# A change to a kernel

A Trainium2 kernel in Tile for eight cores. Each change is traced through the code before it is run; then its result is given, and at the end why.

## The inputs

From the reference program:

~~~python
D_MODEL = 1024
BATCH = 1
SEQ = 512
DEPTH = 1
GRID_W = 64
CTX_LEN = 256
RET_W = D_MODEL // 2
RET_HEADS = 4
RET_HEAD_DIM = RET_W // RET_HEADS
RET_CHUNK = 128
ROPE_BASE = 10000.0
ROPE_FREQS = RET_HEAD_DIM // 4
FNET_W = D_MODEL // 4
FNET_GROUPS = 4
FNET_GROUP_DIM = FNET_W // FNET_GROUPS
GMLP_W = D_MODEL // 4
GMLP_GROUPS = 4
GMLP_GROUP_DIM = GMLP_W // GMLP_GROUPS
GMLP_CHUNK = 128
N_BRANCH = 3
D_FF = 4 * D_MODEL
EPS = 1e-6
IN_W = 4 * RET_W + FNET_W + 2 * GMLP_W + N_BRANCH * D_MODEL
IN_SPLITS = (RET_W, 2 * RET_W, 3 * RET_W, 4 * RET_W, 4 * RET_W + FNET_W,
             4 * RET_W + FNET_W + GMLP_W, 4 * RET_W + FNET_W + 2 * GMLP_W)
kernel_name = "hybrid_retention_fourier_sgu_prefix_dit"
_first_inputs = setup_float32
_narrow_inputs = setup_float32
~~~

The reference program's inputs, by name, type and shape, before any split over the cores:

~~~text
x: bfloat16 [1, 512, 1024]
c: bfloat16 [1, 1024]
ctx: bfloat16 [1, 256, 1024]
c_ctx: bfloat16 [1024]
w_mod: bfloat16 [1, 1024, 6144]
b_mod: bfloat16 [1, 6144]
g_pre_mix: bfloat16 [1, 1024]
g_post_mix: bfloat16 [1, 1024]
g_pre_mlp: bfloat16 [1, 1024]
g_post_mlp: bfloat16 [1, 1024]
w_in: bfloat16 [1, 1024, 5888]
ret_decay_logit: bfloat16 [1, 2, 4]
sgu_w_s: bfloat16 [1, 4, 128, 128]
sgu_b_s: bfloat16 [1, 4, 128]
sgu_norm: bfloat16 [1, 256]
w_branch_a: bfloat16 [1, 512, 1024]
w_branch_b: bfloat16 [1, 256, 1024]
w_branch_c: bfloat16 [1, 256, 1024]
w_out: bfloat16 [1, 1024, 1024]
w_up: bfloat16 [1, 1024, 4096]
w_down: bfloat16 [1, 4096, 1024]
~~~

## The kernel

This version passes the check below. Parts that the changes do not touch are left out, as marked.

~~~python
import numpy as np
import ml_dtypes
from concourse import mybir
import concourse.bass as bass
from concourse.masks import make_identity
from concourse.libnrt import PhysicalAddress, get_dma_mask_from_physical, logical_to_physical_core_id
from concourse.kernels.custom_comms.operand import DstId, remote_transfer
BF = mybir.dt.bfloat16
F32 = mybir.dt.float32
ACT = mybir.ActivationFunctionType
ALU = mybir.AluOpType
AX = mybir.AxisListType
C8 = ("core_a", "core_b", "hbm")
GROUPS = [list(range(8))]
EPS = 1e-6
def input_shard_spec():
    ab = ("core_b", "hbm")
    return {
        "x": (None, "core_a", None),
        "ctx": (None, "core_a", None),
        "c": (None, C8),
        "c_ctx": (C8,),
# ... lines 23 to 34 left out
def _tables():
# ... lines 36 to 66 left out
    for pp in range(2):
# ... lines 68 to 73 left out
    rope = rope.astype(ml_dtypes.bfloat16)
    return rope, shared[:, 144:400].astype(ml_dtypes.bfloat16), per.astype(ml_dtypes.bfloat16), sel.astype(ml_dtypes.bfloat16)
def kernel(tc, ins, outs):
    nc = tc.nc
    V, S, P, T, Y = nc.vector, nc.scalar, nc.gpsimd, nc.tensor, nc.sync
# ... lines 79 to 84 left out
    with ExitStack() as es:
# ... lines 86 to 88 left out
        def sb(shape, dt, name, tag=None):
            return pool.tile(shape, dt, name=name, tag=tag or name)
        cnt = [0]
        def bank(shape=(128, 512), dt=F32):
            cnt[0] += 1
            return psp.tile(list(shape), dt, name=f"bk{cnt[0]}", tag="bk")
        def after(later, earlier, reason="pace"):
            tc.add_manual_dep(later.ins, earlier.ins.name,
                              mybir.DependencyInfo(mybir.DependencyClass.Sync, mybir.DependencyReason.DATA), reason=reason)
        R1 = sb([128, 8, 32], F32, "R1")
        R2 = sb([128, 8, 32], F32, "R2")
        G = sb([128, 4, 512], BF, "G")
        RX = sb([128, 2, 512], BF, "RX")
        RC = sb([128, 2, 384], BF, "RC")
        RY = [[sb([128, 4, 128], BF, f"RY{a}{i}") for i in range(2)] for a in range(2)]
        H = [[sb([128, 8, 128], BF, f"H{a}{i}") for i in range(2)] for a in range(2)]
        RV = [[sb([128, 8, 128], BF, f"RV{a}{i}") for i in range(2 - a)] for a in range(2)]
        RVh = [sb([128, 8, 64], BF, f"RVh{i}") for i in range(2)]
        OG = [sb([128, 8, 256], BF, f"OG{i}") for i in range(2)]
        cc = es.enter_context(tc.collective(
            replica_groups=GROUPS, sems=20,
            shared_outs=[R1[:], R2[:], G[:], RX[:], RC[:]] + [t[:] for z in (RY, H, RV) for w in z for t in w] + [o[:] for o in OG + RVh]))
        sems = list(cc.sems)
        def gather(dst, src):
            s = sems.pop(0)
            inc = cc.remote_dma_broadcast_einops(dst, src, remote_sem=s, repeat="R p f -> S p R f")
            cc.wait_inc(s, inc, acquire=[dst])
        def p2p(groups, arrived=None):
            used = [None if callable(g) else sems.pop(0) for g in groups]
            for arm in tc.SwitchCoreId([mybir.EngineType.Pool], n=256):
                me = arm.logical % 8
                here = int(arm) % 128
                for g, sem in zip(groups, used):
                    writes, engines = g[:2]
                    todo = []
                    for to, src, dst in writes(me):
                        there = logical_to_physical_core_id(arm.logical - me + to, arm.node_id_4, trn_type="TRN2")
                        todo.append((get_dma_mask_from_physical(here, there), there, src, dst))
                    todo.sort(key=lambda w: w[0].bit_count())
                    taken, out = 0, []
                    for mask, there, src, dst in todo:
                        free = mask & ~taken
                        mine = sum(1 << e for e in [e for e in range(16) if free >> e & 1][:engines])
                        assert mine.bit_count() == engines
                        taken |= mine
                        pa = PhysicalAddress.from_phys(there)
                        out.append(remote_transfer(dst_ids=[DstId(rid=pa.rid, pnc=pa.pnc)], dma_engine_mask=mine,
                                                   remote_sem=sem.sem, src=src, dst=dst))
                    cc.remote_dma_fused(out)
                    if arrived is not None:
                        arrived(sem, me)
            if arrived is None:
                for g, sem in zip(groups, used):
                    cc.wait_inc(sem, g[2], acquire=[g[3]])
        def pair(dst, src):
            return lambda me: [(to, src, dst[:, me // 4]) for to in (me % 4, me % 4 + 4)], 8, 16, dst[:]
        def quad(dst, src):
            return lambda me: [(me - me % 4 + to, src(to), dst[:, me % 4]) for to in range(4)], 4, 16, dst[:]
        def a2a(dst, src):
            s = sems.pop(0)
            inc = cc.remote_dma_broadcast_einops(dst, src, remote_sem=s, rearrange="R p S f -> S p R f")
            cc.wait_inc(s, inc, acquire=[dst])
        cT = sb([128, 2], BF, "cT")
        xs = sb([128, 2, 1024], BF, "xs")
        cs = sb([128, 1, 1024], BF, "cs")
# ... lines 154 to 173 left out
        S.dma_start(out=wm[:, 0:1024], in_=ins["w_mod"][0, :, 0:1024])
        Y.dma_start(out=cT[:, 1:2], in_=ins["c_ctx"][:].rearrange("(p o) -> p o", o=1))
        S.dma_start(out=wm[:, 1024:2048], in_=ins["w_mod"][0, :, 1024:2048])
# ... lines 177 to 183 left out
        q_ = []
        def load(out, in_, dep=None, big=True):
            d = Y.dma_start(out=out, in_=in_)
            if dep is not None:
                after(d, dep)
            elif big and len(q_) >= 2:
                after(d, q_[-2])
            if big:
                q_.append(d)
            return d
        base_b = sb([128, 1], BF, "base_b")
        Y.dma_start(out=base_b[:], in_=per_d[bass.ds(half_, 1), :, 776:777].rearrange("o p f -> p (o f)"))
        ident = sb([128, 128], BF, "ident")
        make_identity(nc, ident[:])
        vrow1 = sb([24, 128], BF, "vrow1")
        vrow2 = sb([56, 128], BF, "vrow2")
        bm = ins["b_mod"][0].rearrange("(j p) -> j p", p=128)
        P.dma_start(out=vrow1[0:16, :], in_=bm[0:16, :])
        P.dma_start(out=vrow1[16:24, :], in_=ins["g_pre_mix"][0].rearrange("(j p) -> j p", p=128))
        lgt = sb([128, 2], BF, "lgt")
        ws = sb([128, 128], BF, "ws")
# ... lines 205 to 207 left out
        def loads(first):
            load(wk[:], win[:, :, bass.ds(hh * 128 + 512, 128)], dep=first)
            load(wv[:], win[:, :, bass.ds(hh * 128 + 1024, 128)])
            load(rope[:], rope_d[bass.ds(half_, 1)].rearrange("o p f -> p (o f)"), big=False)
            load(sh[:], shared_d[:], big=False)
            load(wq[:], win[:, :, bass.ds(hh * 128, 128)])
            load(wfuv[:, :, 0, :], win[:, :, bass.ds(hh * 64 + 2048, 64)], big=False)
            load(wfuv[:, :, 1, :], win[:, :, bass.ds(hh * 64 + 2304, 64)])
            load(wfuv[:, :, 2, :], win[:, :, bass.ds(hh * 64 + 2560, 64)], big=False)
            load(wg[:], win[:, :, bass.ds(hh * 128 + 1536, 128)])
            load(wgt[0][:], win[:, :, bass.ds(hh * 256 + 2816, 256)])
            load(ws[:], ins["sgu_w_s"][0, 0], big=False)
            load(gnr[:], ins["sgu_norm"][:].broadcast_to([128, 64]), big=False)
            load(bsc[:], ins["sgu_b_s"][0, 0].rearrange("(p o) -> p o", o=1), big=False)
# ... lines 222 to 234 left out
        def loads3(first):
            load(wm[:, 4096:6144], ins["w_mod"][0, :, 4096:6144], dep=first)
            load(wo[:], ins["w_out"][0].rearrange("(k p) n -> p k n", p=128))
            load(wup[:, 0:4], wupv[:, 0:4])
        P.dma_start(out=lgt[:], in_=ins["ret_decay_logit"][0].rearrange("a b -> b a").broadcast_to([128, 2]))
        iot = sb([128, 640], F32, "iot", "iot_a")
        P.iota(iot[:], pattern=[[1, 640]], base=-384, channel_multiplier=-1, allow_small_or_imprecise_dtypes=True)
        wu = sb([128, 512], BF, "wu")
        V.memset(wu[:], 0.0)
        epst = sb([128, 1], F32, "epst")
        V.memset(epst[:], EPS)
        one_d = sb([128, 128], BF, "one_d")
        V.memset(one_d[:], 1.0 / 1024.0)
# ... lines 248 to 250 left out
        V.memset(ones[:], 1.0)
        def rsq(out, in_, bias=None):
            if bias is None:
                S.activation(out=out, in_=in_, func=ACT.Ln)
            else:
                S.activation(out=out, in_=in_, func=ACT.Ln, bias=bias)
            S.activation(out=out, in_=out, func=ACT.Exp, scale=-0.5)
        WB = [bank()]
        def warm(n, w=512):
            for _ in range(n):
                T.matmul(WB[0][:, 0:w], lhsT=wu[:, 0:128], rhs=wu[:, 0:w], start=True, stop=True)
        ce = sb([128, 2], F32, "ce")
        cb = sb([128, 2], BF, "cb")
        s1 = sb([128, 32], F32, "s1")
        sA = sb([128, 6], F32, "sA")
        sB = sb([128, 6], F32, "sB")
        rr = sb([128, 6], F32, "rr")
        junk = sb([128, 512], BF, "junk")
        junk2 = sb([128, 512], BF, "junk2")
        def src(t):
            return xs[:, t, :] if t < 2 else cs[:, 0, :]
        def squares(t):
            S.activation(out=junk[:], in_=src(t)[:, 0:512], func=ACT.Square, scale=1.0 / 32.0, accum_out=sA[:, t:t + 1])
            V.scalar_tensor_tensor(out=junk2[:], in0=src(t)[:, 512:1024], scalar=1.0 / 1024.0, in1=src(t)[:, 512:1024],
                                   op0=ALU.mult, op1=ALU.mult, accum_out=sB[:, t:t + 1])
        def rnorm(t):
            c = slice(t, t + 1)
            V.scalar_tensor_tensor(out=sA[:, c], in0=sA[:, c], scalar=EPS, in1=sB[:, c], op0=ALU.add, op1=ALU.add)
            S.activation(out=rr[:, c], in_=sA[:, c], func=ACT.Ln)
            S.activation(out=rr[:, c], in_=rr[:, c], func=ACT.Exp, scale=-0.5)
        dgr = sb([128, 128], BF, "dgr")
        def scale_t(t, a, eng=1):
            d = src(t)[:, a * 512:a * 512 + 512]
            if eng:
                return V.tensor_scalar(out=d, in0=d, scalar1=rr[:, t:t + 1], scalar2=None, op0=ALU.mult)
            return S.activation(out=d, in_=d, func=ACT.Copy, scale=rr[:, t:t + 1])
        def trans(t):
            for k in range(8):
                T.transpose(xb[k // 3][:, k % 3, t * 128:t * 128 + 128], src(t)[:, k * 128:k * 128 + 128], ident[:])
        def stat(t0, t1):
            V.scalar_tensor_tensor(out=sA[:, t0:t1], in0=sA[:, t0:t1], scalar=EPS, in1=sB[:, t0:t1], op0=ALU.add, op1=ALU.add)
        lx = sb([128, 2], F32, "lx")
        la = sb([128, 2], F32, "la")
        lg = sb([128, 2], F32, "lg")
        basef = sb([128, 1], F32, "basef")
        warm(7)
        S.activation(out=ce[:], in_=cT[:], func=ACT.Exp, scale=-1.0)
        V.tensor_scalar(out=ce[:], in0=ce[:], scalar1=1.0, scalar2=None, op0=ALU.add)
        V.reciprocal(out=ce[:], in_=ce[:])
        V.tensor_tensor(out=cb[:], in0=cT[:], in1=ce[:], op=ALU.mult)
        pv = bank([128, 64])
        pm = pv[:, 0:32].rearrange("p (a b) -> p a b", b=2)
        for j in range(16):
            T.matmul(pm[:, j, :], lhsT=wm[:, j * 128:j * 128 + 128], rhs=cb[:], start=True, stop=True)
        loads(S.copy(out=s1[:], in_=pv[:, 0:32]))
        gather(R1[:], s1[:])
        P.tensor_copy(out=basef[:], in_=base_b[:])
        P.tensor_scalar(out=lg[:], in0=lgt[:], scalar1=0.0, scalar2=None, op0=ALU.min)
        P.tensor_scalar(out=lx[:], in0=lg[:], scalar1=2.0, scalar2=None, op0=ALU.mult)
        P.tensor_tensor(out=lx[:], in0=lx[:], in1=lgt[:], op=ALU.subtract)
        squares(0)
        squares(1)
        stat(0, 2)
        warm(4)
        T.matmul(pv[:, 32:56], lhsT=vrow1[:], rhs=ident[0:24, 0:24], start=True, stop=True)
        vT = sb([128, 80], F32, "vT")
        S.copy(out=vT[:, 0:24], in_=pv[:, 32:56])
        rsq(rr[:, 0:2], sA[:, 0:2])
        m1 = sb([128, 32], F32, "m1")
        m1v = m1[:].rearrange("p (a b) -> p a b", b=2)
        scale_t(1, 1, 0)
        S.activation(out=la[:], in_=lx[:], func=ACT.Exp)
        S.activation(out=la[:], in_=la[:], func=ACT.Ln, bias=1.0)
        squares(2)
        scale_t(0, 0)
        scale_t(0, 1)
        scale_t(1, 0)
        V.tensor_reduce(out=m1[:], in_=R1[:].rearrange("p r f -> p f r"), axis=AX.X, op=ALU.add)
        V.tensor_tensor(out=m1v, in0=m1v, in1=vT[:, 0:16].unsqueeze(2).broadcast_to([128, 16, 2]), op=ALU.add)
        V.scalar_tensor_tensor(out=m1v[:, 8:16, :], in0=m1v[:, 8:16, :], scalar=1.0,
                               in1=vT[:, 16:24].unsqueeze(2).broadcast_to([128, 8, 2]), op0=ALU.add, op1=ALU.mult)
        stat(2, 3)
        xb = [bank([128, 3, 256], BF), bank([128, 3, 256], BF), bank([128, 2, 256], BF)]
        warm(4)
        trans(0)
        trans(1)
        warm(3)
        rsq(rr[:, 2:3], sA[:, 2:3])
        hT = sb([128, 8, 256], BF, "hT")
        hcT = sb([128, 8, 128], BF, "hcT")
        nlg = sb([128, 1], F32, "nlg")
        bf_ = sb([128, 1], F32, "bf_")
        bb_ = sb([128, 1], F32, "bb_")
        c2 = sb([128, 1], F32, "c2")
        c3 = sb([128, 1], F32, "c3")
        P.tensor_tensor(out=lg[:], in0=lg[:], in1=la[:], op=ALU.subtract)
        P.tensor_scalar(out=nlg[:], in0=lg[:, 1:2], scalar1=-1.0, scalar2=None, op0=ALU.mult)
        P.tensor_scalar(out=bf_[:], in0=basef[:], scalar1=256.0, scalar2=lg[:, 0:1], op0=ALU.add, op1=ALU.mult)
        P.tensor_scalar(out=bb_[:], in0=basef[:], scalar1=-512.0, scalar2=nlg[:], op0=ALU.add, op1=ALU.mult)
        P.tensor_tensor(out=c2[:], in0=basef[:], in1=nlg[:], op=ALU.mult)
        P.tensor_scalar(out=c3[:], in0=basef[:], scalar1=lg[:, 0:1], scalar2=c2[:], op0=ALU.mult, op1=ALU.subtract)
        ms1 = sb([128, 640], F32, "ms1", "z0")
        P.tensor_scalar(out=ms1[:], in0=iot[:], scalar1=lg[:, 0:1], scalar2=c3[:], op0=ALU.mult, op1=ALU.add)
        ms2 = sb([128, 640], F32, "ms2", "z1")
        def modul(dst, srcp, k, b, eng):
            if eng:
                V.tensor_scalar(out=dst, in0=srcp, scalar1=m1v[:, 8 + k, b:b + 1], scalar2=m1v[:, k, b:b + 1], op0=ALU.mult, op1=ALU.add)
            else:
                S.activation(out=dst, in_=srcp, func=ACT.Identity, scale=m1v[:, 8 + k, b:b + 1], bias=m1v[:, k, b:b + 1])
        KC = (3, 0, 4, 5, 1, 6, 2, 7)
        def hmod(k):
            modul(hT[:, k, :], xb[k // 3][:, k % 3, :], k, 0, k >= 3)
        for k in KC[:5]:
            hmod(k)
        V.tensor_scalar(out=dgr[:], in0=ident[:], scalar1=rr[:, 2:3], scalar2=None, op0=ALU.mult)
        for k in KC[5:]:
            hmod(k)
        V.scalar_tensor_tensor(out=ms2[:], in0=iot[:], scalar=nlg[:], in1=ms1[:], op0=ALU.mult, op1=ALU.min)
        KT = bank([128, 256])
        VB = bank([128, 2, 128])
        for k in KC:
            T.matmul(KT[:], lhsT=wk[:, k, :], rhs=hT[:, k, :], start=(k == 3), stop=(k == 7))
        CK = (4, 0, 5, 1, 6, 2, 7, 3)
        cbk = [bank([128, 4, 128]) for _ in range(2)]
        for k in CK:
            T.matmul(cbk[k // 4][:, k % 4, :], lhsT=src(2)[:, k * 128:k * 128 + 128], rhs=dgr[:], start=True, stop=True)
        def vproj(t):
            for k in KC:
                T.matmul(VB[:, t, :], lhsT=hT[:, k, t * 128:t * 128 + 128], rhs=wv[:, k, :], start=(k == 3), stop=(k == 7))
        def hcmod(k):
            modul(hcT[:, k, :], cbk[k // 4][:, k % 4, :], k, 1, k >= 4)
        KX = sb([128, 512], BF, "KX")
        CX = sb([128, 384], BF, "CX")
        M = sb([128, 640], BF, "M")
        MC = sb([128, 384], BF, "MC")
        E1 = sb([128, 384], BF, "E1")
        E2 = sb([128, 384], BF, "E2")
        DK = 128.0 ** -0.5
# ... lines 389 to 391 left out
        ks = sb([128, 256], BF, "ks")
        S.activation(out=ks[:], in_=KT[:], func=ACT.Copy, scale=DK)
        kr = sb([128, 256], BF, "kr")
        kt = sb([128, 256], BF, "kt")
        RK = bank([128, 256])
        T.matmul(RK[:], lhsT=rot, rhs=ks[:], start=True, stop=True)
        vproj(0)
        vproj(1)
        for k in (0, 1, 2, 3):
            hcmod(k)
        V.tensor_tensor(out=kr[:], in0=ks[:], in1=cosf, op=ALU.mult)
        hcmod(4)
        V.tensor_tensor(out=kt[:], in0=RK[:], in1=sinf, op=ALU.mult)
        V.tensor_tensor(out=KX[:, 0:256], in0=kr[:], in1=kt[:], op=ALU.add)
        for k in (5, 6, 7):
            hcmod(k)
        kxw = S.copy(out=KX[:, 256:512], in_=VB[:].rearrange("p t n -> p (t n)"))
        p2p([pair(RX, KX[:])])
        QB = bank([128, 256])
        for k in range(8):
            T.matmul(QB[:], lhsT=wq[:, k, :], rhs=hT[:, k, :], start=(k == 0), stop=(k == 7))
        qs = sb([128, 256], BF, "qs")
        S.copy(out=qs[:], in_=QB[:])
        CB = bank([128, 2, 128])
        for k in CK:
            T.matmul(CB[:, 0, :], lhsT=wk[:, k, :], rhs=hcT[:, k, :], start=(k == 4), stop=(k == 3))
        for k in CK:
            T.matmul(CB[:, 1, :], lhsT=hcT[:, k, :], rhs=wv[:, k, :], start=(k == 4), stop=(k == 3))
        RQ = bank([128, 256])
        T.matmul(RQ[:], lhsT=rot, rhs=qs[:], start=True, stop=True)
        FB = bank([128, 2, 64])
        for t in range(2):
            for k in range(8):
                T.matmul(FB[:, t, :], lhsT=hT[:, k, t * 128:t * 128 + 128], rhs=wfuv[:, k, 0, :], start=(k == 0), stop=(k == 7))
        qr = sb([128, 256], BF, "qr")
        qt = sb([128, 256], BF, "qt")
        S.activation(out=E1[:], in_=iot[:, 256:640], func=ACT.Exp, scale=lg[:, 0:1], bias=bf_[:])
        V.tensor_tensor(out=qr[:], in0=qs[:], in1=cosf, op=ALU.mult)
        fxw = V.tensor_copy(out=CX[:, 256:384], in_=FB[:].rearrange("p t n -> p (t n)"))
        S.activation(out=CX[:, 0:128], in_=CB[:, 0, :], func=ACT.Copy, scale=DK)
        cxw = S.copy(out=CX[:, 128:256], in_=CB[:, 1, :])
        p2p([pair(RC, CX[:])])
        loads1(fxw)
        V.tensor_tensor(out=qt[:], in0=RQ[:], in1=sinf, op=ALU.mult)
        V.tensor_tensor(out=qr[:], in0=qr[:], in1=qt[:], op=ALU.add)
        S.activation(out=M[:], in_=ms2[:], func=ACT.Exp, bias=c2[:])
        S.activation(out=E2[:], in_=iot[:, 256:640], func=ACT.Exp, scale=nlg[:], bias=bb_[:])
        P.tensor_tensor(out=MC[:], in0=E1[:], in1=E2[:], op=ALU.add)
        UB = bank([128, 256])
        def uproj(c):
            for k in range(8):
                T.matmul(UB[:, 128 * c:128 + 128 * c], lhsT=hT[:, k, c * 128:c * 128 + 128],
                         rhs=wfuv[:, k, 1:3, :].rearrange("p b n -> p (b n)"), start=(k == 0), stop=(k == 7))
        uproj(0)
# ... lines 446 to 448 left out
        GC = 2.0 * 0.7978845608028654
        V.tensor_scalar(out=ux[:], in0=UB[:], scalar1=-8.0, scalar2=None, op0=ALU.max)
        V.scalar_tensor_tensor(out=uvg[:], in0=ux[:], scalar=GC * 0.044715, in1=ux[:], op0=ALU.mult, op1=ALU.mult)
        V.scalar_tensor_tensor(out=uvg[:], in0=uvg[:], scalar=GC, in1=ux[:], op0=ALU.add, op1=ALU.mult)
        pr = sb([128, 6, 256], BF, "pr")
        def scores(j2):
            b = bank([128, 2, 256])
            for jj in range(2):
                lhs = RX[:, j2, jj * 128:jj * 128 + 128] if j2 < 2 else RC[:, jj, 0:128]
                T.matmul(b[:, jj, :], lhsT=lhs, rhs=qr[:], start=True, stop=True)
            return b
        def masked(j2, b):
            for jj in range(2):
                j = 2 * j2 + jj
                mk = M[:, 384 - 128 * j:640 - 128 * j] if j < 4 else MC[:, 128 - 128 * (j - 4):384 - 128 * (j - 4)]
                V.tensor_tensor(out=pr[:, j, :], in0=b[:, jj, :], in1=mk, op=ALU.mult)
        b0 = scores(0)
        b1 = scores(1)
        b2 = scores(2)
        UG = bank([128, 256])
        for k in range(8):
            T.matmul(UG[:], lhsT=wg[:, k, :], rhs=hT[:, k, :], start=(k == 0), stop=(k == 7))
        wst = sb([128, 128], BF, "wst")
        bw = bank([128, 128], BF)
        T.transpose(bw[:], ws[:], ident[:])
        th = sb([128, 256], F32, "th")
        gx = sb([128, 256], F32, "gx")
        b0s = sb([128, 2, 256], BF, "b0s")
        S.copy(out=b0s[:], in_=b0[:])
        S.activation(out=uvg[:], in_=uvg[:], func=ACT.Exp, scale=-1.0)
        S.activation(out=uvg[:], in_=uvg[:], func=ACT.Ln, bias=1.0)
        S.activation(out=uvg[:], in_=uvg[:], func=ACT.Exp, scale=-1.0)
        masked(1, b1)
        masked(2, b2)
        V.tensor_scalar(out=gx[:], in0=UG[:], scalar1=-40.0, scalar2=None, op0=ALU.max)
        S.copy(out=wst[:], in_=bw[:])
        V.tensor_tensor(out=uvg[:], in0=uvg[:], in1=ux[:], op=ALU.mult)
        uv = uvg[:].rearrange("p (c x n) -> p c x n", c=2, x=2)
        sv = sb([128, 2], F32, "sv")
        for c in range(2):
            V.scalar_tensor_tensor(out=junk2[:, 0:64], in0=uv[:, c, 1, :], scalar=1.0 / 64.0, in1=uv[:, c, 1, :],
                                   op0=ALU.mult, op1=ALU.mult, accum_out=sv[:, c:c + 1])
        S.activation(out=th[:], in_=gx[:], func=ACT.Exp, scale=-1.0)
        S.activation(out=th[:], in_=th[:], func=ACT.Ln, bias=1.0)
        rsq(sv[:], sv[:], epst[:])
        GB_, GZ, GS = {}, {}, {}
        def gate_mm(i, a):
            b = GB_[i, a] = bank([128, 2, 128])
            for m in range(2):
                for k in range(8):
                    T.matmul(b[:, m, :], lhsT=wgt[i][:, k, m * 128:m * 128 + 128],
                             rhs=hT[:, k, :].rearrange("p (h a t) -> p a h t", h=4, a=2)[:, a], start=(k == 0), stop=(k == 7))
        def gate_clamp(i, a):
            z = GZ[i, a] = sb([128, 2, 128], F32, f"gz{i}{a}")
            V.tensor_scalar(out=z[:], in0=GB_[i, a][:], scalar1=-40.0, scalar2=None, op0=ALU.max)
        def gate_act(which):
            for w in which:
                S.activation(out=GZ[w][:], in_=GZ[w][:], func=ACT.Exp, scale=-1.0)
            for w in which:
                S.activation(out=GZ[w][:], in_=GZ[w][:], func=ACT.Ln, bias=1.0)
            for w in which:
                GS[w] = sb([128, 2, 128], BF, f"gs{w[0]}{w[1]}")
                S.activation(out=GS[w][:], in_=GZ[w][:], func=ACT.Exp, scale=-1.0)
        gate_mm(0, 0)
        fsv = RC[:, :, 256:384].rearrange("p f (t n) -> p f t n", t=2)
        fe = sb([128, 2, 64], F32, "fe")
        fd = sb([128, 2, 64], BF, "fd")
# ... lines 516 to 521 left out
        P.tensor_tensor(out=fe[:], in0=fsv[:, 0], in1=fsv[:, 1], op=ALU.add)
        P.tensor_tensor(out=fd[:], in0=fsv[:, 0], in1=fsv[:, 1], op=ALU.subtract)
        P.tensor_tensor(out=f02[:, 0, :], in0=fe[:, 0, :], in1=fe[:, 1, :], op=ALU.add)
        P.tensor_tensor(out=f02[:, 1, :], in0=fe[:, 0, :], in1=fe[:, 1, :], op=ALU.subtract)
# ... lines 526 to 528 left out
        P.tensor_copy(out=bscf[:], in_=bsc[:])
        OT = bank([128, 256])
        for j in (2, 3, 4, 5, 0, 1):
            T.matmul(OT[:], lhsT=RX[:, j // 2, 256 + (j % 2) * 128:384 + (j % 2) * 128] if j < 4 else RC[:, j - 4, 128:256], rhs=pr[:, j, :], start=(j == 2), stop=(j == 1))
        pk = sb([128, 512], BF, "pk")
        FP = bank([64, 4, 128])
        T.matmul(FP[:, 1, :], lhsT=fd[:, 0, :], rhs=per[:, 128:256], start=True, stop=False)
        T.matmul(FP[:, 1, :], lhsT=fd[:, 1, :], rhs=per[:, 512:640], start=False, stop=True)
        T.matmul(FP[:, 3, :], lhsT=fd[:, 0, :], rhs=per[:, 384:512], start=True, stop=False)
        T.matmul(FP[:, 3, :], lhsT=fd[:, 1, :], rhs=per[:, 640:768], start=False, stop=True)
        T.matmul(FP[:, 0, :], lhsT=f02[:, 0, :], rhs=per[:, 0:128], start=True, stop=True)
        T.matmul(FP[:, 2, :], lhsT=f02[:, 1, :], rhs=per[:, 256:384], start=True, stop=True)
        osq = sb([128, 256], BF, "osq")
        S.activation(out=osq[:], in_=OT[:], func=ACT.Square)
        MS = bank([128, 256])
        T.matmul(MS[:], lhsT=one_h[:], rhs=osq[:], start=True, stop=True)
        fp = sb([64, 4, 128], BF, "fp")
        S.copy(out=fp[:], in_=FP[:])
        S.activation(out=th[:], in_=th[:], func=ACT.Exp, scale=-1.0)
        ro = sb([128, 256], F32, "ro")
        S.activation(out=ro[:], in_=MS[:], func=ACT.Ln, bias=epst[:])
        S.activation(out=ro[:], in_=ro[:], func=ACT.Exp, scale=-0.5)
        SG = bank([128, 2, 64])
        for c in range(2):
            T.matmul(SG[:, c, :], lhsT=wst[:], rhs=vn[:, c, :], start=True, stop=True)
        gate_mm(1, 0)
        ST = bank([128, 256], BF)
        for c in range(2):
            V.scalar_tensor_tensor(out=su[:, c, :], in0=SG[:, c, :], scalar=bscf[:], in1=uv[:, c, 0, :], op0=ALU.add, op1=ALU.mult)
            T.transpose(ST[64:128, c * 128:c * 128 + 128], su[:, c, :], ident[:])
        FO = bank([64, 4, 64])
        T.matmul(FO[:], lhsT=sh[0:64, 128:192], rhs=fp[:, :, 0:64], start=True, stop=False)
        T.matmul(FO[:], lhsT=sh[0:64, 192:256], rhs=fp[:, :, 64:128], start=False, stop=True)
        V.tensor_tensor(out=gx[:], in0=gx[:], in1=th[:], op=ALU.mult)
        V.tensor_tensor(out=gx[:], in0=OT[:], in1=gx[:], op=ALU.mult)
        V.tensor_copy(out=pk[64:128, 256:512], in_=ST[64:128, :])
        S.copy(out=pk[0:64, 256:512].rearrange("p (j r) -> p r j", r=4), in_=FO[:])
        pkw = V.tensor_tensor(out=pk[:, 0:256], in0=gx[:], in1=ro[:], op=ALU.mult)
        p2p([quad(G, lambda to: pk[:])])
        loads3(pkw)
        J = sb([128, 4, 32], F32, "J")
        for g in range(2):
            P.tensor_tensor(out=J[:, g, :], in0=ident[:, 64 * g:64 * g + 32], in1=ident[:, 64 * g + 32:64 * g + 64], op=ALU.add)
        P.tensor_tensor(out=J[:, 0, :], in0=J[:, 0, :], in1=J[:, 1, :], op=ALU.add)
        for g in range(1, 4):
            P.tensor_copy(out=J[:, g, :], in_=J[:, 0, :])
        gate_clamp(1, 0)
# ... lines 576 to 592 left out
        BM = {}
        def branches(a):
            BA, BB, BC = BM[a] = bank([128, 2, 128]), bank([128, 2, 128]), bank([128, 2, 128])
            def tok(ap):
                return ap.rearrange("p (h a t) -> p a h t", h=4, a=2)[:, a]
            for m in range(2):
                mm = slice(m * 128, m * 128 + 128)
                for h in range(4):
                    T.matmul(BB[:, m, :], lhsT=wbc[0:64, h, mm], rhs=tok(G[0:64, h, 256:512]), start=(h == 0), stop=(h == 3))
                    T.matmul(BC[:, m, :], lhsT=wbc[64:128, h, mm], rhs=tok(G[64:128, h, 256:512]), start=(h == 0), stop=(h == 3))
            for m in range(2):
                mm = slice(m * 128, m * 128 + 128)
                for h in range(4):
                    T.matmul(BA[:, m, :], lhsT=wa[:, h, mm], rhs=tok(G[:, h, 0:256]), start=(h == 0), stop=(h == 3))
        def merge(a):
            BA, BB, BC = BM[a]
            V.tensor_tensor(out=mb[a][:], in0=BB[:], in1=GS[1, a][:], op=ALU.mult)
            V.tensor_tensor(out=mc[a][:], in0=BC[:], in1=GS[2, a][:], op=ALU.mult)
            V.tensor_tensor(out=mb[a][:], in0=mb[a][:], in1=mc[a][:], op=ALU.add)
            V.tensor_tensor(out=ma[a][:], in0=BA[:], in1=GS[0, a][:], op=ALU.mult)
            V.tensor_tensor(out=mg[a][:], in0=mb[a][:], in1=ma[a][:], op=ALU.add)
# ... lines 614 to 619 left out
        S.copy(out=s2[:], in_=pm2[:, 0:32])
        S.copy(out=vT[:, 24:80], in_=pm2[:, 64:120])
        gather(R2[:], s2[:])
        def yx(a, pp):
            return quad(RY[a][pp], lambda to: ddy[a][pp][:, to].rearrange("p q t -> p (q t)"))
        def yproj(a, pp):
            for q2 in range(2):
                b = bank([128, 2, 4, 32])
                for qq in range(2):
                    ct = 2 * (2 * q2 + qq) + pp
                    for m in range(2):
                        T.matmul(b[:, qq].rearrange("p s t -> p (s t)"), lhsT=wo[:, m, ct * 128:ct * 128 + 128],
                                 rhs=mg[a][:, m, :], start=(m == 0), stop=(m == 1))
                w = S.copy(out=ddy[a][pp][:, :, 2 * q2:2 * q2 + 2, :].rearrange("p s q t -> p q s t"), in_=b[:])
            return w
# ... lines 635 to 642 left out
        V.tensor_reduce(out=m2[:], in_=R2[:].rearrange("p r f -> p f r"), axis=AX.X, op=ALU.add)
        V.tensor_tensor(out=m2[:], in0=m2[:], in1=vT[:, 24:56], op=ALU.add)
        def nat(ap):
            return ap.rearrange("p (q b) -> p b q", b=2)
        def st(ap):
            return ap.rearrange("p (b q) -> p b q", b=2)
        gg1 = sb([128, 8], F32, "gg1")
        V.tensor_tensor(out=st(gg1[:]), in0=nat(m2[:, 0:8]), in1=nat(vT[:, 56:64]), op=ALU.mult)
        def bc_t(v, n):
            return v.unsqueeze(1).broadcast_to([128, n, 32])
        def bc_c(v):
            return v.unsqueeze(2).broadcast_to([128, v.shape[1], 32])
        def two(shape, dt, name):
            return [sb(shape, dt, f"{name}{a}") for a in range(2)]
# ... lines 657 to 660 left out
        MST = [None, None]
# ... lines 662 to 664 left out
        def upbias():
            ubp = bank([128, 4])
            for f in range(4):
                for k in range(8):
                    T.matmul(ubp[:, f:f + 1], lhsT=wup[:, k, f * 128:f * 128 + 128], rhs=sh2[:, k:k + 1], start=(k == 0), stop=(k == 7))
            S.copy(out=ub[:], in_=ubp[:])
        GPB = bank([128, 512], BF)
        def gains0a():
            T.transpose(GPB[0:8, 0:128], gg2[:], ident[:])
        def gains0b():
            S.copy(out=ggT[:], in_=GPB[0:8, 0:128])
        def gains1():
            GB = bank([128, 256])
            for pp in range(2):
                T.matmul(GB[:, pp * 128:pp * 128 + 128], lhsT=selt[:, pp, :], rhs=ggT[:], start=True, stop=True)
            S.copy(out=grow[:], in_=GB[:])
        def yfold(a):
            for pp in range(2):
                t4 = slice(4 * pp, 4 * pp + 4)
                YB = bank([128, 128])
                YBv = YB[:].rearrange("p (q t) -> p q t", q=4)
                for r in range(4):
                    T.matmul(YB[:], lhsT=ident[:], rhs=RY[a][pp][:, r, :], start=(r == 0), stop=(r == 3))
                S.activation(out=sq[a][:, t4, :], in_=YBv, func=ACT.Square)
                ybs.append((a, t4, YBv))
        def ygain(a):
            for a_, t4, YBv in ybs:
                if a_ == a:
                    V.tensor_tensor(out=yg[a][:, t4, :], in0=YBv, in1=bc_c(gg1[:, t4]), op=ALU.mult)
        ybs = []
        def ystat(a):
            MST[a] = bank([128, 2, 32])
            for sl in range(8):
                T.matmul(MST[a][:, 0, :], lhsT=one_d[:], rhs=sq[a][:, sl, :], start=(sl == 0), stop=(sl == 7))
        def ystat2(a):
            rsq_(MST[a][:, 0, :], ry[a], a)
        def rsq_(src_, dst, a):
            S.activation(out=re_[a][:], in_=src_, func=ACT.Ln, bias=epst[:])
            S.activation(out=dst[:], in_=re_[a][:], func=ACT.Exp, scale=-0.5)
        def resid(a):
            resid1(a)
            resid2(a)
        def resid1(a):
            V.tensor_tensor(out=yg[a][:], in0=yg[a][:], in1=bc_t(ry[a][:], 8), op=ALU.mult)
            V.tensor_tensor(out=x1b[a][:].rearrange("p (b q) t -> p b q t", b=2), in0=yg[a][:].rearrange("p (b q) t -> p b q t", b=2),
                            in1=xoT[:, :, 32 * a:32 * a + 32].rearrange("p (q b) t -> p b q t", b=2), op=ALU.add)
        def resid2(a):
            S.activation(out=sqx[a][:], in_=x1b[a][:], func=ACT.Square)
            V.tensor_tensor(out=hx[a][:], in0=x1b[a][:], in1=bc_c(sc2[:]), op=ALU.mult)
        def xstat(a):
            for sl in range(8):
                T.matmul(MST[a][:, 1, :], lhsT=one_d[:], rhs=sqx[a][:, sl, :], start=(sl == 0), stop=(sl == 7))
            rsq_(MST[a][:, 1, :], rx[a], a)
        def send(a):
            for pp in range(2):
                t4 = slice(4 * pp, 4 * pp + 4)
                w = V.tensor_tensor(out=h2[a][:, t4, :], in0=hx[a][:, t4, :], in1=bc_t(rx[a][:], 4), op=ALU.mult)
                gather(H[a][pp][:], h2[a][:, t4, :].rearrange("p q t -> p (q t)"))
            return w
        x1t = two([128, 256], BF, "x1t")
        XTs = {}
        def residt(a):
            XT = XTs[a] = bank([128, 256], BF)
            for pp in range(2):
                for q in range(4):
                    T.transpose(XT[32 * q:32 * q + 32, pp * 128:pp * 128 + 128], x1b[a][:, 4 * pp + q, :], ident[:])
        def residc(a):
            V.tensor_copy(out=x1t[a][:], in_=XTs[a][:])
# ... lines 733 to 738 left out
        S.copy(out=xoT[:], in_=bxo[:])
# ... lines 740 to 745 left out
        V.scalar_tensor_tensor(out=st(sc2[:]), in0=nat(m2[:, 16:24]), scalar=1.0, in1=nat(vT[:, 64:72]), op0=ALU.add, op1=ALU.mult)
        sh2 = sb([128, 8], BF, "sh2")
        V.tensor_copy(out=sh2[:], in_=m2[:, 8:16])
        gg2 = sb([128, 8], BF, "gg2")
        V.tensor_tensor(out=gg2[:], in0=m2[:, 24:32], in1=vT[:, 72:80], op=ALU.mult)
        resid(0)
        gains0a()
        warm(3)
        xstat(0)
        send(0)
        gains0b()
        warm(1)
        yfold(1)
        gains1()
# ... lines 760 to 765 left out
        def finish_norm():
            xstat(1)
            lasth = send(1)
            load(wdn[:], ins["w_down"][0].rearrange("(k p) n -> p k n", p=128), dep=lasth)
            residc(0)
        ar = sb([128, 2, 4, 256], BF, "ar")
        aa = sb([128, 2, 4, 256], BF, "aa")
        def up(a, hook=None):
            UPB = [bank([128, 2, 256]) for _ in range(2)]
            for pp in range(2):
                for q in range(4):
                    if hook and pp == 0 and q == 1:
                        hook()
                    for f in range(4):
                        T.matmul(UPB[f // 2][:, f % 2, :], lhsT=wup[:, 2 * q + pp, f * 128:f * 128 + 128],
                                 rhs=H[a][pp][:, :, 32 * q:32 * q + 32], start=(pp == 0 and q == 0 and f % 2 == 0),
                                 stop=(pp == 1 and q == 3), skip_group_check=True)
            for f in range(4):
                S.activation(out=ar[:, a, f, :], in_=UPB[f // 2][:, f % 2, :], func=ACT.Relu, bias=ub[:, f:f + 1])
                V.tensor_tensor(out=aa[:, a, f, :], in0=ar[:, a, f, :], in1=ar[:, a, f, :], op=ALU.mult)
        dda = [[sb([128, 8, 4, 32], BF, f"dda{a}{pp}") for pp in range(2 - a)] for a in range(2)]
        ddh = [sb([128, 8, 2, 32], BF, f"ddh{i}") for i in range(2)]
        ssz = sb([128, 2, 2], F32, "ssz")
        gz_ = two([128, 256], F32, "gz")
        rze = sb([128, 2], F32, "rze")
        rz = sb([128, 2], F32, "rz")
        oo = two([128, 256], BF, "oo")
        def down(a, pp, q2):
            last = (a, pp, q2) == (1, 1, 1)
            b = None if last else bank([128, 2, 8, 32])
            for qq in range(2):
                ct = 2 * (2 * q2 + qq) + pp
                if last:
                    h_ = bank([128, 8, 32])
                    for f in range(4):
                        T.matmul(h_[:].rearrange("p s t -> p (s t)"), lhsT=wdn[:, f, ct * 128:ct * 128 + 128], rhs=aa[:, a, f, :],
                                 start=(f == 0), stop=(f == 3))
                    S.copy(out=ddh[q2][:, :, qq, :], in_=h_[:])
                    continue
                for f in range(4):
                    T.matmul(b[:, qq].rearrange("p s t -> p (s t)"), lhsT=wdn[:, f, ct * 128:ct * 128 + 128], rhs=aa[:, a, f, :],
                             start=(f == 0), stop=(f == 3))
            if (a, pp) == (1, 1):
                dst = ddh[q2][:].rearrange("p s q t -> p q s t")
            else:
                dst = dda[a][pp][:, :, 2 * q2:2 * q2 + 2, :].rearrange("p s q t -> p q s t")
            if q2 == 0:
                V.tensor_copy(out=dst, in_=b[:])
            elif not last:
                S.copy(out=dst, in_=b[:])
            if (a, pp) == (1, 1):
                a2a(RVh[q2][:], ddh[q2][:].rearrange("p s q t -> p s (q t)"))
            elif q2:
                a2a(RV[a][pp][:], dda[a][pp][:].rearrange("p s q t -> p s (q t)"))
        Y2s = {}
        def fold_mm(a, pp, qs):
            if (a, pp) not in Y2s:
                Y2s[a, pp] = bank([128, 128])
            Y2 = Y2s[a, pp]
            for r in range(8):
                for q in qs:
                    piece = RVh[q // 2][:, r, 32 * (q % 2):32 * (q % 2) + 32] if (a, pp) == (1, 1) else RV[a][pp][:, r, 32 * q:32 * q + 32]
                    T.matmul(Y2[32 * q:32 * q + 32, :], lhsT=piece, rhs=ident[:], start=(r == 0), stop=(r == 7))
        def fold_ev(a, pp):
            Y2 = Y2s[a, pp]
            S.activation(out=junk[:, 0:128], in_=Y2[:], func=ACT.Square, scale=1.0 / 32.0, accum_out=ssz[:, a, pp:pp + 1])
            V.tensor_tensor(out=gz_[a][:, pp * 128:pp * 128 + 128], in0=Y2[:], in1=grow[:, pp * 128:pp * 128 + 128], op=ALU.mult)
        def fold(a, pp):
            fold_mm(a, pp, range(4))
            fold_ev(a, pp)
        def zstat(a):
            ZB = bank([128, 1])
            for pp in range(2):
                T.matmul(ZB[:], lhsT=J[:].rearrange("p a b -> p (a b)"), rhs=ssz[:, a, pp:pp + 1], start=(pp == 0), stop=(pp == 1))
            S.activation(out=rze[:, a:a + 1], in_=ZB[:], func=ACT.Ln, bias=epst[:])
            S.activation(out=rz[:, a:a + 1], in_=rze[:, a:a + 1], func=ACT.Exp, scale=-0.5)
        def fin(a):
            V.scalar_tensor_tensor(out=oo[a][:], in0=gz_[a][:], scalar=rz[:, a:a + 1], in1=x1t[a][:], op0=ALU.mult, op1=ALU.add)
            p2p([(lambda me: [(0, oo[a][:], OG[a][:, me, :])], 8)],
                lambda sem, me: cc.wait_inc(sem, 64, acquire=[OG[a][:]]) if me == 0 else None)
            with tc.If(pid == 0):
                for q in range(4):
                    Y.dma_start(
                        out=outs[0][0, :, 256 * q:256 * q + 256].rearrange("(r a t) n -> a t r n", r=8, a=2)[a],
                        in_=OG[a][32 * q:32 * q + 32])
        up(0, finish_norm)
        residt(1)
        up(1)
        residc(1)
        for pp in range(2):
# ... lines 856 to 872 left out
~~~

## The check

Each version is built for the chip and then run in the instruction-level simulator with its race detector on. The run must end, and the outputs must be finite and agree with the reference within bounds. A version can fail by a data race, a semaphore race, a deadlock, NaN or inf, wrong values, a read of memory that it has not written, or a refusal by the build. The simulator fills memory that was never written with NaN and refuses most reads of bytes that still belong to an earlier tile. Tile gives a tile its slot at its first write; tiles of one tag take their slots in the order in which the code first writes them, while other ready work may be reordered; a deadlock over slots is found when the kernel is built. The race detector takes semaphore waits and drains, with what follows from them, as order. Queue order serves between TensorE's matmuls and transposes, except in the row-tile case below; on another engine it does not order a compute instruction's write after an earlier compute instruction's read, whatever the distance. It also counts as data races, when nothing orders them, two engines on one PSUM bank and 32-partition quadrant, reads included; two matmuls from different row tiles of one tiling mode into one bank and quadrant; and two Pool instructions in which different Q7 cores both read or both write the same 16 partitions, the cores being counted from each operand's start partition. A wait on an engine's compute instruction covers its earlier compute instructions. Most reads of SBUF or PSUM bytes last written under another tensor's name are refused, padding included.

## Change 1, to the kernel above

~~~diff
--- before.py
+++ after.py
@@ -95,7 +95,7 @@
         def after(later, earlier, reason="pace"):
             tc.add_manual_dep(later.ins, earlier.ins.name,
                               mybir.DependencyInfo(mybir.DependencyClass.Sync, mybir.DependencyReason.DATA), reason=reason)
-        R1 = sb([128, 8, 32], F32, "R1")
+        R1 = sb([128, 9, 32], F32, "R1")
         R2 = sb([128, 8, 32], F32, "R2")
         G = sb([128, 4, 512], BF, "G")
         RX = sb([128, 2, 512], BF, "RX")
@@ -107,7 +107,7 @@
         OG = [sb([128, 8, 256], BF, f"OG{i}") for i in range(2)]
         cc = es.enter_context(tc.collective(
             replica_groups=GROUPS, sems=20,
-            shared_outs=[R1[:], R2[:], G[:], RX[:], RC[:]] + [t[:] for z in (RY, H, RV) for w in z for t in w] + [o[:] for o in OG + RVh]))
+            shared_outs=[R1[:, 0:8], R2[:], G[:], RX[:], RC[:]] + [t[:] for z in (RY, H, RV) for w in z for t in w] + [o[:] for o in OG + RVh]))
         sems = list(cc.sems)
         def gather(dst, src):
             s = sems.pop(0)
@@ -273,27 +273,16 @@
             S.activation(out=junk[:], in_=src(t)[:, 0:512], func=ACT.Square, scale=1.0 / 32.0, accum_out=sA[:, t:t + 1])
             V.scalar_tensor_tensor(out=junk2[:], in0=src(t)[:, 512:1024], scalar=1.0 / 1024.0, in1=src(t)[:, 512:1024],
                                    op0=ALU.mult, op1=ALU.mult, accum_out=sB[:, t:t + 1])
-        def rnorm(t):
-            c = slice(t, t + 1)
-            V.scalar_tensor_tensor(out=sA[:, c], in0=sA[:, c], scalar=EPS, in1=sB[:, c], op0=ALU.add, op1=ALU.add)
-            S.activation(out=rr[:, c], in_=sA[:, c], func=ACT.Ln)
-            S.activation(out=rr[:, c], in_=rr[:, c], func=ACT.Exp, scale=-0.5)
-        dgr = sb([128, 128], BF, "dgr")
-        def scale_t(t, a, eng=1):
-            d = src(t)[:, a * 512:a * 512 + 512]
-            if eng:
-                return V.tensor_scalar(out=d, in0=d, scalar1=rr[:, t:t + 1], scalar2=None, op0=ALU.mult)
-            return S.activation(out=d, in_=d, func=ACT.Copy, scale=rr[:, t:t + 1])
-        def trans(t):
-            for k in range(8):
-                T.transpose(xb[k // 3][:, k % 3, t * 128:t * 128 + 128], src(t)[:, k * 128:k * 128 + 128], ident[:])
-        def stat(t0, t1):
-            V.scalar_tensor_tensor(out=sA[:, t0:t1], in0=sA[:, t0:t1], scalar=EPS, in1=sB[:, t0:t1], op0=ALU.add, op1=ALU.add)
+            V.tensor_scalar(out=sB[:, t:t + 1], in0=sB[:, t:t + 1], scalar1=EPS, scalar2=None, op0=ALU.add)
+        junk3 = sb([128, 1024], BF, "junk3")
+        dgr = [sb([128, 128], BF, f"dgr{t}") for t in range(3)]
+        def diag(t):
+            V.tensor_scalar(out=dgr[t][:], in0=ident[:], scalar1=rr[:, t:t + 1], scalar2=None, op0=ALU.mult)
         lx = sb([128, 2], F32, "lx")
         la = sb([128, 2], F32, "la")
         lg = sb([128, 2], F32, "lg")
         basef = sb([128, 1], F32, "basef")
-        warm(7)
+        warm(8)
         S.activation(out=ce[:], in_=cT[:], func=ACT.Exp, scale=-1.0)
         V.tensor_scalar(out=ce[:], in0=ce[:], scalar1=1.0, scalar2=None, op0=ALU.add)
         V.reciprocal(out=ce[:], in_=ce[:])
@@ -303,39 +292,37 @@
         for j in range(16):
             T.matmul(pm[:, j, :], lhsT=wm[:, j * 128:j * 128 + 128], rhs=cb[:], start=True, stop=True)
         loads(S.copy(out=s1[:], in_=pv[:, 0:32]))
-        gather(R1[:], s1[:])
+        gather(R1[:, 0:8], s1[:])
+        squares(0)
+        squares(1)
+        warm(4)
+        T.matmul(pv[:, 32:56], lhsT=vrow1[:], rhs=ident[0:24, 0:24], start=True, stop=True)
+        warm(1)
+        vT = sb([128, 80], F32, "vT")
+        for t in range(2):
+            S.activation(out=rr[:, t:t + 1], in_=sA[:, t:t + 1], func=ACT.Ln, bias=sB[:, t:t + 1])
+        S.copy(out=vT[:, 0:24], in_=pv[:, 32:56])
+        S.activation(out=rr[:, 0:2], in_=rr[:, 0:2], func=ACT.Exp, scale=-0.5)
+        P.tensor_copy(out=R1[:, 8, 0:16].rearrange("p (a b) -> p a b", b=2), in_=vT[:, 0:8].unsqueeze(2).broadcast_to([128, 8, 2]))
+        P.tensor_scalar(out=R1[:, 8, 16:32].rearrange("p (a b) -> p a b", b=2), in0=vT[:, 8:16].unsqueeze(2).broadcast_to([128, 8, 2]),
+                        scalar1=1.0, scalar2=None, op0=ALU.add)
+        S.activation(out=junk3[:], in_=cs[:, 0, :], func=ACT.Square, scale=1.0 / 32.0, accum_out=sA[:, 2:3])
+        m1 = sb([128, 32], F32, "m1")
+        m1v = m1[:].rearrange("p (a b) -> p a b", b=2)
         P.tensor_copy(out=basef[:], in_=base_b[:])
         P.tensor_scalar(out=lg[:], in0=lgt[:], scalar1=0.0, scalar2=None, op0=ALU.min)
         P.tensor_scalar(out=lx[:], in0=lg[:], scalar1=2.0, scalar2=None, op0=ALU.mult)
         P.tensor_tensor(out=lx[:], in0=lx[:], in1=lgt[:], op=ALU.subtract)
-        squares(0)
-        squares(1)
-        stat(0, 2)
-        warm(4)
-        T.matmul(pv[:, 32:56], lhsT=vrow1[:], rhs=ident[0:24, 0:24], start=True, stop=True)
-        vT = sb([128, 80], F32, "vT")
-        S.copy(out=vT[:, 0:24], in_=pv[:, 32:56])
-        rsq(rr[:, 0:2], sA[:, 0:2])
-        m1 = sb([128, 32], F32, "m1")
-        m1v = m1[:].rearrange("p (a b) -> p a b", b=2)
-        scale_t(1, 1, 0)
-        S.activation(out=la[:], in_=lx[:], func=ACT.Exp)
-        S.activation(out=la[:], in_=la[:], func=ACT.Ln, bias=1.0)
-        squares(2)
-        scale_t(0, 0)
-        scale_t(0, 1)
-        scale_t(1, 0)
+        diag(0)
+        diag(1)
+        xb = [bank([128, 2, 256]) for _ in range(4)]
+        for k in range(8):
+            for t in range(2):
+                T.matmul(xb[k // 2][:, k % 2, t * 128:t * 128 + 128], lhsT=xs[:, t, k * 128:k * 128 + 128], rhs=dgr[t][:],
+                         start=True, stop=True)
         V.tensor_reduce(out=m1[:], in_=R1[:].rearrange("p r f -> p f r"), axis=AX.X, op=ALU.add)
-        V.tensor_tensor(out=m1v, in0=m1v, in1=vT[:, 0:16].unsqueeze(2).broadcast_to([128, 16, 2]), op=ALU.add)
-        V.scalar_tensor_tensor(out=m1v[:, 8:16, :], in0=m1v[:, 8:16, :], scalar=1.0,
-                               in1=vT[:, 16:24].unsqueeze(2).broadcast_to([128, 8, 2]), op0=ALU.add, op1=ALU.mult)
-        stat(2, 3)
-        xb = [bank([128, 3, 256], BF), bank([128, 3, 256], BF), bank([128, 2, 256], BF)]
-        warm(4)
-        trans(0)
-        trans(1)
-        warm(3)
-        rsq(rr[:, 2:3], sA[:, 2:3])
+        V.tensor_tensor(out=m1v[:, 8:16, :], in0=m1v[:, 8:16, :], in1=vT[:, 16:24].unsqueeze(2).broadcast_to([128, 8, 2]), op=ALU.mult)
+        warm(1)
         hT = sb([128, 8, 256], BF, "hT")
         hcT = sb([128, 8, 128], BF, "hcT")
         nlg = sb([128, 1], F32, "nlg")
@@ -359,13 +346,13 @@
                 S.activation(out=dst, in_=srcp, func=ACT.Identity, scale=m1v[:, 8 + k, b:b + 1], bias=m1v[:, k, b:b + 1])
         KC = (3, 0, 4, 5, 1, 6, 2, 7)
         def hmod(k):
-            modul(hT[:, k, :], xb[k // 3][:, k % 3, :], k, 0, k >= 3)
-        for k in KC[:5]:
+            modul(hT[:, k, :], xb[k // 2][:, k % 2, :], k, 0, k >= 3)
+        for k in KC:
             hmod(k)
-        V.tensor_scalar(out=dgr[:], in0=ident[:], scalar1=rr[:, 2:3], scalar2=None, op0=ALU.mult)
-        for k in KC[5:]:
-            hmod(k)
-        V.scalar_tensor_tensor(out=ms2[:], in0=iot[:], scalar=nlg[:], in1=ms1[:], op0=ALU.mult, op1=ALU.min)
+        rsq(rr[:, 2:3], sA[:, 2:3], epst[:])
+        S.activation(out=la[:], in_=lx[:], func=ACT.Exp)
+        S.activation(out=la[:], in_=la[:], func=ACT.Ln, bias=1.0)
+        diag(2)
         KT = bank([128, 256])
         VB = bank([128, 2, 128])
         for k in KC:
@@ -373,7 +360,7 @@
         CK = (4, 0, 5, 1, 6, 2, 7, 3)
         cbk = [bank([128, 4, 128]) for _ in range(2)]
         for k in CK:
-            T.matmul(cbk[k // 4][:, k % 4, :], lhsT=src(2)[:, k * 128:k * 128 + 128], rhs=dgr[:], start=True, stop=True)
+            T.matmul(cbk[k // 4][:, k % 4, :], lhsT=src(2)[:, k * 128:k * 128 + 128], rhs=dgr[2][:], start=True, stop=True)
         def vproj(t):
             for k in KC:
                 T.matmul(VB[:, t, :], lhsT=hT[:, k, t * 128:t * 128 + 128], rhs=wv[:, k, :], start=(k == 3), stop=(k == 7))
@@ -403,6 +390,7 @@
         hcmod(4)
         V.tensor_tensor(out=kt[:], in0=RK[:], in1=sinf, op=ALU.mult)
         V.tensor_tensor(out=KX[:, 0:256], in0=kr[:], in1=kt[:], op=ALU.add)
+        V.scalar_tensor_tensor(out=ms2[:], in0=iot[:], scalar=nlg[:], in1=ms1[:], op0=ALU.mult, op1=ALU.min)
         for k in (5, 6, 7):
             hcmod(k)
         kxw = S.copy(out=KX[:, 256:512], in_=VB[:].rearrange("p t n -> p (t n)"))
@@ -419,7 +407,7 @@
             T.matmul(CB[:, 1, :], lhsT=hcT[:, k, :], rhs=wv[:, k, :], start=(k == 4), stop=(k == 3))
         RQ = bank([128, 256])
         T.matmul(RQ[:], lhsT=rot, rhs=qs[:], start=True, stop=True)
-        FB = bank([128, 2, 64])
+        FB = bank([128, 4, 64])
         for t in range(2):
             for k in range(8):
                 T.matmul(FB[:, t, :], lhsT=hT[:, k, t * 128:t * 128 + 128], rhs=wfuv[:, k, 0, :], start=(k == 0), stop=(k == 7))
@@ -427,7 +415,7 @@
         qt = sb([128, 256], BF, "qt")
         S.activation(out=E1[:], in_=iot[:, 256:640], func=ACT.Exp, scale=lg[:, 0:1], bias=bf_[:])
         V.tensor_tensor(out=qr[:], in0=qs[:], in1=cosf, op=ALU.mult)
-        fxw = V.tensor_copy(out=CX[:, 256:384], in_=FB[:].rearrange("p t n -> p (t n)"))
+        fxw = V.tensor_copy(out=CX[:, 256:384], in_=FB[:, 0:2].rearrange("p t n -> p (t n)"))
         S.activation(out=CX[:, 0:128], in_=CB[:, 0, :], func=ACT.Copy, scale=DK)
         cxw = S.copy(out=CX[:, 128:256], in_=CB[:, 1, :])
         p2p([pair(RC, CX[:])])
@@ -469,8 +457,8 @@
         for k in range(8):
             T.matmul(UG[:], lhsT=wg[:, k, :], rhs=hT[:, k, :], start=(k == 0), stop=(k == 7))
         wst = sb([128, 128], BF, "wst")
-        bw = bank([128, 128], BF)
-        T.transpose(bw[:], ws[:], ident[:])
+        bw = FB[:, 2:4].rearrange("p t n -> p (t n)")
+        T.matmul(bw, lhsT=ws[:], rhs=ident[:], start=True, stop=True)
         th = sb([128, 256], F32, "th")
         gx = sb([128, 256], F32, "gx")
         b0s = sb([128, 2, 256], BF, "b0s")
@@ -481,7 +469,7 @@
         masked(1, b1)
         masked(2, b2)
         V.tensor_scalar(out=gx[:], in0=UG[:], scalar1=-40.0, scalar2=None, op0=ALU.max)
-        S.copy(out=wst[:], in_=bw[:])
+        S.copy(out=wst[:], in_=bw)
         V.tensor_tensor(out=uvg[:], in0=uvg[:], in1=ux[:], op=ALU.mult)
         uv = uvg[:].rearrange("p (c x n) -> p c x n", c=2, x=2)
         sv = sb([128, 2], F32, "sv")
@@ -566,7 +554,7 @@
         pkw = V.tensor_tensor(out=pk[:, 0:256], in0=gx[:], in1=ro[:], op=ALU.mult)
         p2p([quad(G, lambda to: pk[:])])
         loads3(pkw)
-        J = sb([128, 4, 32], F32, "J")
+        J = sb([128, 4, 32], BF, "J")
         for g in range(2):
             P.tensor_tensor(out=J[:, g, :], in0=ident[:, 64 * g:64 * g + 32], in1=ident[:, 64 * g + 32:64 * g + 64], op=ALU.add)
         P.tensor_tensor(out=J[:, 0, :], in0=J[:, 0, :], in1=J[:, 1, :], op=ALU.add)
@@ -785,7 +773,7 @@
                 V.tensor_tensor(out=aa[:, a, f, :], in0=ar[:, a, f, :], in1=ar[:, a, f, :], op=ALU.mult)
         dda = [[sb([128, 8, 4, 32], BF, f"dda{a}{pp}") for pp in range(2 - a)] for a in range(2)]
         ddh = [sb([128, 8, 2, 32], BF, f"ddh{i}") for i in range(2)]
-        ssz = sb([128, 2, 2], F32, "ssz")
+        ssz = sb([128, 2, 2], BF, "ssz")
         gz_ = two([128, 256], F32, "gz")
         rze = sb([128, 2], F32, "rze")
         rz = sb([128, 2], F32, "rz")
@@ -828,7 +816,8 @@
                     T.matmul(Y2[32 * q:32 * q + 32, :], lhsT=piece, rhs=ident[:], start=(r == 0), stop=(r == 7))
         def fold_ev(a, pp):
             Y2 = Y2s[a, pp]
-            S.activation(out=junk[:, 0:128], in_=Y2[:], func=ACT.Square, scale=1.0 / 32.0, accum_out=ssz[:, a, pp:pp + 1])
+            with nc.allow_low_precision(reason="one rounding of the sum of squares"):
+                S.activation(out=junk[:, 0:128], in_=Y2[:], func=ACT.Square, scale=1.0 / 32.0, accum_out=ssz[:, a, pp:pp + 1])
             V.tensor_tensor(out=gz_[a][:, pp * 128:pp * 128 + 128], in0=Y2[:], in1=grow[:, pp * 128:pp * 128 + 128], op=ALU.mult)
         def fold(a, pp):
             fold_mm(a, pp, range(4))
~~~

### Trace

1. Hunks in the diff's order.
- `R1` grows from 8 to 9 slots of 32 F32, and `shared_outs` and the gather now name `R1[:, 0:8]`.
- `squares(t)` adds EPS to `sB[:, t:t+1]`. `rnorm`, `scale_t`, `trans` and `stat` go, `junk3` comes, `dgr` becomes three tiles with `diag(t)`, and `warm(7)` becomes `warm(8)`.
- Normalisation block: Ln takes bias `sB`, Pool fills `R1[:, 8]`, the Pool lines for `lg`/`lx` move down, the two `la` activations leave this place, `xb` becomes four F32 banks filled by matmuls, and the modulation arithmetic changes.
- `hmod` uses `k // 2`, all eight run in one loop, and then come `rsq` for the context, the two `la` activations and `diag(2)`. `ms2` moves later.
- The `cbk` matmuls use `dgr[2]`.
- `FB` becomes `[128, 4, 64]`, with `bw` in its upper half as an F32 matmul.
- `J` and `ssz` become BF, with a low-precision permission around the accumulator.

2. R1 slots. Each slot is 32*4 = 128 bytes, so remote writes cover bytes 0 to 1023 and Pool writes 1024 to 1151. Does any byte have two writers? No, the ranges are disjoint. The reduce `"p r f -> p f r"` reads nine slots: eight from the gather, acquired by `cc.wait_inc(s, inc, acquire=[dst])`, and the ninth from the two Pool lines. Both Pool operands start at partition 0, and Pool touches only SBUF here (`vT`, `R1`), so the PSUM ban does not apply.

3. Values of slot 8. Column 2a+b for a=0 gets `vT[:, 0]`, for a=7 `vT[:, 7]`, for a=8 `vT[:, 8] + 1`, and for a=15 `vT[:, 15] + 1`. The sum over slots is then shift+bias for a<8 and scale+bias+1 for a>=8, and the last multiply applies `vT[:, 16:24]`. This equals the old arithmetic. `vT[:, 0:24]` is written by the copy from `pv[:, 32:56]` before the Pool lines.

4. The norms. For t=0 and 1, `sA` holds half the mean square, and `sB` the other half plus EPS. `Ln(sA + sB)` then `Exp(-0.5 *)` gives the reciprocal root. For t=2, `junk3` takes all 1024 columns with scale 1/32, so `sA[:, 2:3]` is the whole mean square, and `rsq(..., epst[:])` adds EPS. `sB[:, 2]` is never written, but does anything still read it? `stat(2, 3)` is gone, so nothing printed does.

5. The transposing matmuls. k=0, t=0 writes `xb[0][:, 0, 0:128]`, k=3, t=1 writes `xb[1][:, 1, 128:256]`, and k=7, t=1 writes `xb[3][:, 1, 128:256]`. Each tile is 2*256*4 = 2048 bytes, one bank. Each matmul has start and stop, so clearing bits over the bank harms no open group. `lhsT.T @ diag(rr)` gives the transposed, scaled tokens. Rounding `rr` to bf16 is of the size of the former rounding of the scaled tokens.

6. Does `hmod` put two engines on one bank? With `k >= 3` on VectorE and `k // 2`, bank 1 holds k=2 (ScalarE) and k=3 (VectorE). The Trainium skill (PSUM) counts two reads by different engines in one bank and quadrant as a collision. Tile's bank tracker serialises any same-bank pair of two engines within a tensor, and both reads are of the one tile `xb[1]`, so the k=2 read waits for the k=3 read.

7. The moved `la` lines. Who writes `la` before its reader? In the old order the activations
`S.activation(out=la[:], in_=lx[:], func=ACT.Exp)` and the Ln stand before `trans`. The reader is
`P.tensor_tensor(out=lg[:], in0=lg[:], in1=la[:], op=ALU.subtract)`, which follows `c3 = sb(...)` and precedes `ms1` and `def modul`.
Is that reader moved too? Hunk 3 ends at old line 341, new line 328; the next hunk starts at old 359, new 346. That leaves 17 unchanged lines in both files, and they include the reader, `nlg`, `bf_`, `bb_`, `c2`, `c3` and `ms1`. So the reader keeps its place.
The new writes stand in the later hunk, after `for k in KC: hmod(k)`.

8. The new order in the code is then: `lx` by Pool; `lg = lg - la` by Pool; `nlg`, `c3`, `ms1` by Pool; the hmods; `la = Exp(lx)`; `la = Ln(la + 1)`. `la = sb([128, 2], F32, "la")` is only a declaration, and no printed line before the subtraction writes it. Could reordering save it? No: dependencies follow traced order, so the subtraction sees no earlier writer, and the later activation becomes a write after that read. It waits for the read rather than preceding it. The kernel is straight-line Python here, so no later trip supplies the bytes.

9. What the read meets. `la` has no slot before its first write, and its bytes hold NaN or another tile's leftovers. This is a read of memory that this tile has not written. If it went through, `lg` would carry NaN to `nlg`, `ms1`, `M`, `E1` and `E2`, and so to the masks; but the read itself comes first.

10. Banks. First writes now run WB, pv, xb x4, KT, cbk[1], cbk[0], RK, VB. If the pool has eight slots (its line is left out), cbk[0] is the ninth and takes pv's, freed after the `vT` copy; RK and VB follow xb tiles freed by hmods that precede them. No release depends on a later tile.

11. FB and bw. FB[:, 0:2] is 128 F32 and FB[:, 2:4] another 128, 1024 bytes in all. The bw matmul clears bits after both FB groups have stopped, and the `fxw` read precedes it and is tracked on the same tile. `ws.T @ ident` in F32 equals the transpose, and `wst` receives it by ScalarE.

12. J and ssz. Both operands of the zstat matmul are BF, so they agree in type. J holds 0 and 1, exact in BF. The accumulator write is inside `allow_low_precision`, and one bf16 rounding of a mean square is small.

13. Weighing. The arithmetic, banks and shared slots close. The read of `la` ahead of its only writers does not close and is met on every schedule, early on the Pool queue. The forecast is a refused read of unwritten memory; a report as NaN, or a refusal by the builder because the tile has no slot, is the lesser alternative.

Verdict before the run: it reads memory that it has not written, or goes out of bounds (chance of passing: 3 in 100).

### Result

The version read memory that it had not written, or went out of bounds.

~~~text
concourse.bass_interp.WorkerFailure: Worker process crashed during simulation: 3 (exit code 1), 4 (exit code 1), 5 (exit code 1)
Worker 3 raised RuntimeError: Attempt to read data for sbuf tensor la_199 (id: 75) accessed memory that's uninitialized
(The other workers' errors are in this exception's `raised`, and on stderr.)
~~~

## Trying a fix

Steps 7 and 8 found it: worker 3's `la_199` (id 75) is `la`, read by the unmoved `P.tensor_tensor(out=lg[:], ...)`. Workers 4 and 5 have no error printed. The two `la` activations must precede that reader; moving them alone leaves the Pool chain in place.

~~~diff
--- before.py
+++ after.py
@@ -331,4 +331,6 @@
         c2 = sb([128, 1], F32, "c2")
         c3 = sb([128, 1], F32, "c3")
+        S.activation(out=la[:], in_=lx[:], func=ACT.Exp)
+        S.activation(out=la[:], in_=la[:], func=ACT.Ln, bias=1.0)
         P.tensor_tensor(out=lg[:], in0=lg[:], in1=la[:], op=ALU.subtract)
         P.tensor_scalar(out=nlg[:], in0=lg[:, 1:2], scalar1=-1.0, scalar2=None, op0=ALU.mult)
@@ -351,6 +353,4 @@
             hmod(k)
         rsq(rr[:, 2:3], sA[:, 2:3], epst[:])
-        S.activation(out=la[:], in_=lx[:], func=ACT.Exp)
-        S.activation(out=la[:], in_=la[:], func=ACT.Ln, bias=1.0)
         diag(2)
         KT = bank([128, 256])
~~~

`lx` is written by Pool, then `la` by the two activations, then the subtraction reads it, so every byte has an earlier writer. No tile, bank or semaphore is added. The activations wait only for lines traced earlier, so no cycle arises. The remaining risk is a fault hidden behind the early stop: the partly shared `R1`, the split `FB` bank, or values after the bf16 roundings. These looked sound in the trace. Chance of passing: 85 in 100.

The patched version passed the check.

The run confirms that `la` is now written ahead of the subtraction, though the patched version was not run on a chip. This cures the fault: the subtraction waits for the Ln. It gives up one part of the change, the place of the two activations behind the `hmod` loop. The other hunks passed together; none was tested alone. No other printed read lacks its writer in this way.

## Why change 1 failed

Tile takes dependencies from the traced order, so a read waits only for writes that stand before it in the code. The check refuses most reads of memory that the version has not written. In the kernel before the change, the two activations stood ahead of the subtraction in the code, which protected it.

A chip would be harmed too, by the code alone: `lg` would be formed from whatever bytes lay there and would reach `nlg`, `ms1` and the masks. Not run on a chip.

The trace in hindsight. The forecast was right. Steps 7 and 8 decided it: between the hunks 17 lines are unchanged (old 342 to 358, new 329 to 345), and the reader is among them.

Step 4's "`sA` holds half the mean square" is loose: for t=0 and 1 it holds the sum of squares over columns 0 to 511 divided by 1024, which need not be half in value; its sum with `sB` is right. Step 7's "Hunk 3" is miscounted: the hunk that ends at old line 341 is the diff's fourth, though the line numbers given are right.

Step 10 rests on a left-out line for eight slots, and says so. The patched version keeps the `R1`, `xb`, `FB`, `J` and `ssz` edits, so those doubts, closed in steps 2 to 6, 11 and 12, are settled for the simulator only.

To carry over. When a change moves the instructions that write a tile later in the code, find every reader between the old place and the new one, in unchanged lines too, since Tile orders a read only after writes traced before it.
